# Gated-delta phase: SBUF order of the convolution output, hand-over of the region to the residual prefetch, and Vector-engine order around the last heads

A Trainium2 kernel in raw Bass, reviewed for correctness before it was run.

## The reference

~~~python
import jax, jax.numpy as jnp
from jax import lax
import numpy as np
D_MODEL = 2048
BATCH = 1
SEQ = 256
DEPTH = 2
DEC_BATCH = 8
DEC_SEQ = 8
PAST_LEN = 2048
PAGE_SIZE = 128
N_MIXERS = 2
N_DELTA_LAYERS = (DEPTH + 1) // N_MIXERS
N_POOL_LAYERS = DEPTH // N_MIXERS
EXPAND = 2
D_INNER = EXPAND * D_MODEL
HEAD_DIM = 128
N_QK_HEADS = D_MODEL // HEAD_DIM
N_V_HEADS = D_INNER // HEAD_DIM
QK_DIM = N_QK_HEADS * HEAD_DIM
CONV_WIDTH = 4
CONV_DIM = 2 * QK_DIM + D_INNER
DELTA_IN_DIM = CONV_DIM + D_INNER + 2 * N_V_HEADS
CHUNK = 64
POOL_WINDOWS = (2, 4, 8, 16)
N_POOL_GROUPS = len(POOL_WINDOWS)
POOL_GROUP_DIM = D_INNER // N_POOL_GROUPS
POOL_BUF = max(POOL_WINDOWS) - 1
NORM_EPS = 1e-6
kernel_name = 'hybrid_gated_delta_pool_decoder_step'
def rmsnorm(x, w):
    xf = x.astype(jnp.float32)
    y = xf * lax.rsqrt(jnp.mean(xf * xf, axis=-1, keepdims=True) + NORM_EPS)
    return (y * w.astype(jnp.float32)).astype(x.dtype)
def l2norm(x):
    return x * lax.rsqrt(jnp.sum(x * x, axis=-1, keepdims=True) + NORM_EPS)
def causal_conv(x, buf, w):
    t = x.shape[1]
    xp = jnp.concatenate([buf.astype(x.dtype), x], axis=1)
    y = w[0] * xp[:, 0:t]
    for j in range(1, CONV_WIDTH):
        y = y + w[j] * xp[:, j:j + t]
    return jax.nn.silu(y), xp[:, -(CONV_WIDTH - 1):].astype(buf.dtype)
def _to_chunks(a, n, c):
    b, t = a.shape[:2]
    a = jnp.pad(a, [(0, 0), (0, n * c - t)] + [(0, 0)] * (a.ndim - 2))
    a = a.reshape((b, n, c) + a.shape[2:])
    return jnp.transpose(a, (1, 0, 3, 2) + tuple(range(4, a.ndim)))
def gated_delta_rule(q, k, v, g, beta, s0):
    b, t, h, _ = q.shape
    dv = v.shape[-1]
    c = min(CHUNK, t)
    n = -(-t // c)
    q, k, v = _to_chunks(q, n, c), _to_chunks(k, n, c), _to_chunks(v, n, c)
    g, beta = _to_chunks(g, n, c), _to_chunks(beta, n, c)
    gc = jnp.cumsum(g, axis=-1)
    diff = gc[..., :, None] - gc[..., None, :]
    incl = jnp.tril(jnp.ones((c, c), dtype=bool))
    strict = jnp.tril(jnp.ones((c, c), dtype=bool), -1)
    decay_incl = jnp.exp(jnp.where(incl, diff, -jnp.inf))
    decay_strict = jnp.where(strict, decay_incl, 0.0)
    kb = k * beta[..., None]
    lmat = jnp.einsum('nbhcd,nbhed->nbhce', kb, k) * decay_strict
    eye = jnp.eye(c, dtype=jnp.float32)
    tmat = lax.linalg.triangular_solve(lmat + eye, jnp.broadcast_to(eye, lmat.shape),
                                       left_side=True, lower=True, unit_diagonal=True)
    u_base = jnp.einsum('nbhce,nbhef->nbhcf', tmat, v * beta[..., None])
    w_dec = jnp.einsum('nbhce,nbhed->nbhcd', tmat, kb * jnp.exp(gc)[..., None])
    qk = jnp.einsum('nbhcd,nbhed->nbhce', q, k) * decay_incl
    qg = q * jnp.exp(gc)[..., None]
    g_last = gc[..., -1]
    kdec = k * jnp.exp(g_last[..., None] - gc)[..., None]
    def step(s, xs):
        u_b, w_c, qg_c, qk_c, kd_c, gl = xs
        u = u_b - jnp.einsum('bhcd,bhde->bhce', w_c, s)
        o = jnp.einsum('bhcd,bhde->bhce', qg_c, s) + jnp.einsum('bhce,bhef->bhcf', qk_c, u)
        s = s * jnp.exp(gl)[..., None, None] + jnp.einsum('bhcd,bhce->bhde', kd_c, u)
        return s, o
    s_final, o = lax.scan(step, s0, (u_base, w_dec, qg, qk, kdec, g_last))
    o = jnp.transpose(o, (1, 0, 3, 2, 4)).reshape(b, n * c, h, dv)[:, :t]
    return o, s_final
def delta_mixer(h, s0, conv_buf, w_in, conv_w, a_log, dt_bias, o_norm_w, w_out):
    b, t, _ = h.shape
    proj = h @ w_in
    qkv, z, beta_raw, a_raw = jnp.split(
        proj, [CONV_DIM, CONV_DIM + D_INNER, CONV_DIM + D_INNER + N_V_HEADS], axis=-1)
    qkv, conv_new = causal_conv(qkv, conv_buf, conv_w)
    q, k, v = jnp.split(qkv.astype(jnp.float32), [QK_DIM, 2 * QK_DIM], axis=-1)
    rep = N_V_HEADS // N_QK_HEADS
    q = jnp.repeat(l2norm(q.reshape(b, t, N_QK_HEADS, HEAD_DIM)) * (HEAD_DIM ** -0.5), rep, axis=2)
    k = jnp.repeat(l2norm(k.reshape(b, t, N_QK_HEADS, HEAD_DIM)), rep, axis=2)
    v = v.reshape(b, t, N_V_HEADS, HEAD_DIM)
    beta = jax.nn.sigmoid(beta_raw.astype(jnp.float32))
    g = -jnp.exp(a_log.astype(jnp.float32)) * jax.nn.softplus(
        a_raw.astype(jnp.float32) + dt_bias.astype(jnp.float32))
    o, s_new = gated_delta_rule(q, k, v, g, beta, s0.astype(jnp.float32))
    o = rmsnorm(o, o_norm_w) * jax.nn.silu(z.astype(jnp.float32).reshape(b, t, N_V_HEADS, HEAD_DIM))
    out = o.reshape(b, t, D_INNER).astype(h.dtype) @ w_out
    return out, s_new.astype(s0.dtype), conv_new
def pool_mixer(h, buf, start_pos, w_in, w_group, scale, w_out):
    b, t, _ = h.shape
    proj = h @ w_in
    u, z = jnp.split(proj, [D_INNER], axis=-1)
    xp = jnp.concatenate([buf.astype(u.dtype), u], axis=1).astype(jnp.float32)
    cs = jnp.pad(jnp.cumsum(xp, axis=1), ((0, 0), (1, 0), (0, 0)))
    end = cs[:, POOL_BUF + 1:POOL_BUF + 1 + t]
    pos = start_pos + jnp.arange(t, dtype=jnp.int32)
    means = []
    for gi, win in enumerate(POOL_WINDOWS):
        sl = slice(gi * POOL_GROUP_DIM, (gi + 1) * POOL_GROUP_DIM)
        start = cs[:, POOL_BUF + 1 - win:POOL_BUF + 1 - win + t, sl]
        cnt = jnp.minimum(pos + 1, win).astype(jnp.float32)[None, :, None]
        means.append((end[..., sl] - start) / cnt)
    pooled = jnp.concatenate(means, axis=-1) - xp[:, POOL_BUF:]
    mixed = jnp.einsum('btgc,gcd->btgd', pooled.reshape(b, t, N_POOL_GROUPS, POOL_GROUP_DIM),
                       w_group.astype(jnp.float32)).reshape(b, t, D_INNER)
    y = mixed * scale.astype(jnp.float32) * jax.nn.silu(z.astype(jnp.float32))
    out = y.astype(h.dtype) @ w_out
    return out, xp[:, -POOL_BUF:].astype(buf.dtype)
def setup_inputs(seed: int = 0) -> dict:
    key = jax.random.key(seed)
    ks = jax.random.split(key, 20)
    f32 = jnp.float32
    nd, npl = N_DELTA_LAYERS, N_POOL_LAYERS
    dt = jnp.exp(jax.random.uniform(ks[7], (nd, N_V_HEADS), f32, np.log(1e-3), np.log(1e-1)))
    return {
        'x_prompt': jax.random.normal(ks[0], (BATCH, SEQ, D_MODEL), f32),
        'x_sample': jax.random.normal(ks[1], (DEC_BATCH, DEC_SEQ, D_MODEL), f32),
        'state_delta': 0.1 * jax.random.normal(ks[2], (nd, DEC_BATCH, N_V_HEADS, HEAD_DIM, HEAD_DIM), f32),
        'cache_conv': jax.random.normal(ks[3], (nd, DEC_BATCH, CONV_WIDTH - 1, CONV_DIM), f32),
        'cache_pool': jax.random.normal(ks[4], (npl, DEC_BATCH, POOL_BUF, D_INNER), f32),
        'norm_w': 1.0 + 0.02 * jax.random.normal(ks[5], (DEPTH, D_MODEL), f32),
        'final_norm_w': 1.0 + 0.02 * jax.random.normal(ks[6], (D_MODEL,), f32),
        'delta_w_in': jax.random.normal(ks[8], (nd, D_MODEL, DELTA_IN_DIM), f32) * D_MODEL ** -0.5,
        'delta_conv_w': jax.random.normal(ks[9], (nd, CONV_WIDTH, CONV_DIM), f32) * CONV_WIDTH ** -0.5,
        'delta_a_log': jnp.log(jax.random.uniform(ks[10], (nd, N_V_HEADS), f32, 1.0, 16.0)),
        'delta_dt_bias': dt + jnp.log(-jnp.expm1(-dt)),
        'delta_o_norm_w': 1.0 + 0.02 * jax.random.normal(ks[11], (nd, HEAD_DIM), f32),
        'delta_w_out': jax.random.normal(ks[12], (nd, D_INNER, D_MODEL), f32) * D_INNER ** -0.5,
        'pool_w_in': jax.random.normal(ks[13], (npl, D_MODEL, 2 * D_INNER), f32) * D_MODEL ** -0.5,
        'pool_w_group': jax.random.normal(ks[14], (npl, N_POOL_GROUPS, POOL_GROUP_DIM, POOL_GROUP_DIM), f32) * POOL_GROUP_DIM ** -0.5,
        'pool_scale': 1.0 + 0.02 * jax.random.normal(ks[15], (npl, D_INNER), f32),
        'pool_w_out': jax.random.normal(ks[16], (npl, D_INNER, D_MODEL), f32) * D_INNER ** -0.5,
    }
def reference(x_prompt, x_sample, state_delta, cache_conv, cache_pool, norm_w, final_norm_w,
              delta_w_in, delta_conv_w, delta_a_log, delta_dt_bias, delta_o_norm_w, delta_w_out,
              pool_w_in, pool_w_group, pool_scale, pool_w_out):
    bp = x_prompt.shape[0]
    s_zero = jnp.zeros((bp,) + state_delta.shape[2:], state_delta.dtype)
    c_zero = jnp.zeros((bp,) + cache_conv.shape[2:], cache_conv.dtype)
    p_zero = jnp.zeros((bp,) + cache_pool.shape[2:], cache_pool.dtype)
    hp, hs = x_prompt, x_sample
    sd_p, cc_p, cp_p, sd_s, cc_s, cp_s = [], [], [], [], [], []
    for i in range(DEPTH):
        j = i // N_MIXERS
        np_in, ns_in = rmsnorm(hp, norm_w[i]), rmsnorm(hs, norm_w[i])
        if i % N_MIXERS == 0:
            ws = (delta_w_in[j], delta_conv_w[j], delta_a_log[j], delta_dt_bias[j],
                  delta_o_norm_w[j], delta_w_out[j])
            op, sp, cp = delta_mixer(np_in, s_zero, c_zero, *ws)
            os_, ss, cs = delta_mixer(ns_in, state_delta[j], cache_conv[j], *ws)
            sd_p.append(sp); cc_p.append(cp); sd_s.append(ss); cc_s.append(cs)
        else:
            ws = (pool_w_in[j], pool_w_group[j], pool_scale[j], pool_w_out[j])
            op, pp = pool_mixer(np_in, p_zero, 0, *ws)
            os_, ps = pool_mixer(ns_in, cache_pool[j], PAST_LEN, *ws)
            cp_p.append(pp); cp_s.append(ps)
        hp = hp + op
        hs = hs + os_
    y_prompt = rmsnorm(hp, final_norm_w)
    y_sample = rmsnorm(hs, final_norm_w)
    new_state_delta_p = jnp.stack(sd_p)
    new_cache_conv_p = jnp.stack(cc_p)
    new_cache_pool_p = jnp.stack(cp_p)
    new_state_delta_s = jnp.stack(sd_s)
    new_cache_conv_s = jnp.stack(cc_s)
    new_cache_pool_s = jnp.stack(cp_s)
    return (y_prompt, y_sample, new_state_delta_p, new_cache_conv_p, new_cache_pool_p,
            new_state_delta_s, new_cache_conv_s, new_cache_pool_s)
_drawn_inputs = setup_inputs
def setup_inputs(seed=0):
    import zlib
    import numpy as np
    out = dict(_drawn_inputs(seed))
    spreads = {}
    factors = {'final_norm_w': 2.789, 'delta_o_norm_w': 4.822, 'pool_scale': 6.801}
    for name, (base, spread) in spreads.items():
        noise = np.random.default_rng([zlib.crc32(name.encode()), seed]).standard_normal(out[name].shape)
        drawn = base * np.exp(spread * noise) if base else spread * noise
        out[name] = __import__('jax').numpy.asarray(drawn.astype(out[name].dtype))
    for name, factor in factors.items():
        out[name] = (out[name] * factor).astype(out[name].dtype)
    return out
~~~

## The kernel before

This version passed the check below.

Parts that the change does not touch are left out, as marked.

~~~python
import concourse.bass as bass
from concourse import mybir
P = 128
NPT, NSEQ, SLEN = 256, 8, 8
T = NPT + NSEQ * SLEN
DM, DI = 2048, 4096
KT = DM // P
NH = DM // P
QKV = 2 * DM + DI
TAPS = 4
SW = SLEN + TAPS - 1
S_AT = NPT + TAPS - 1
CW = S_AT + NSEQ * SW
CV = CW - (TAPS - 1)
WINDOWS = (2, 4, 8, 16)
NG = len(WINDOWS)
PB = max(WINDOWS) - 1
PSW = SLEN + PB
PS_AT = PB + NPT
PW = PS_AT + NSEQ * PSW
EPS = 1e-6
NEG = -1e30
TILE_LEVELS = 5
BL = 32
LEVEL_16 = 4
PK = 4
LEAD = 2
F32, F32R, U8 = mybir.dt.float32, mybir.dt.float32r, mybir.dt.uint8
ALU = mybir.AluOpType
ACT = mybir.ActivationFunctionType
HEADS = 4
OUT_A = HEADS + 12 * NH
POOL = OUT_A + 64
OUT_B = POOL + 40 * NG
EARLY = 6
J_POOL = 16
J_OUT_B = J_POOL + 12 * NG
V_SCALE, V_O = 3 * KT, 5 * KT
GC, NBETA, HBETA, NBE, EGC, DEC = (5 * k for k in range(6))
EGL = 30
EGC_SWAP, NBE_ODD = 50, 52
def build(nc, x_prompt, x_sample, state_delta, cache_conv, cache_pool, norm_w, final_norm_w, delta_w_in,
          delta_conv_w, delta_a_log, delta_dt_bias, delta_o_norm_w, delta_w_out, pool_w_in, pool_w_group,
          pool_scale, pool_w_out, y_prompt, y_sample, new_sd_p, new_cc_p, new_cp_p, new_sd_s, new_cc_s, new_cp_s):
    def place(at, name, shape, dt=F32):
        size = 1 if dt == U8 else 4
        for n in shape:
            size *= n
        t = nc.alloc_sbuf_tensor_at(name, [P] + list(shape), dt, offset=at[0])
        at[0] += (size + 31) // 32 * 32
        return t
    m = [(nc.sbuf_base + 31) // 32 * 32]
    y = list(m)
    xhi = place(m, "xhi", [KT, T], F32R)
    xlo = place(m, "xlo", [KT, T], F32R)
    wraw = place(m, "wraw", [4, PK * 256])
    whi = place(m, "whi", [4, PK * 256], F32R)
    wlo = place(m, "wlo", [4, PK * 256], F32R)
    branch = place(m, "branch", [2 * KT, T])
    ident = place(m, "ident", [P])
    ones = place(m, "ones", [P])
    mask_p = place(m, "mask_p", [P])
    mask_s = place(m, "mask_s", [P])
    level = place(m, "level", [TILE_LEVELS, BL], U8)
    seqmask = place(m, "seqmask", [NSEQ])
    minushalf = place(m, "minushalf", [8])
    vecs = place(m, "vecs", [96])
    convw = place(m, "convw", [NH, 4, TAPS])
    table = place(m, "table", [NH, 53])
    small = place(m, "small", [64])
    shared = m[0]
    a = [shared]
    convin = place(a, "convin", [4, CW])
    zraw = place(a, "zraw", [2, T])
    cc_in = place(a, "cc_in", [P])
    cc_out = place(a, "cc_out", [P])
    tail = place(a, "tail", [4, 32])
    silu = place(a, "silu", [4, CV])
    convout = place(a, "convout", [4, CV])
    gate = place(a, "gate", [2, T])
    samp = place(a, "samp", [4, P])
    k_tok = place(a, "k_tok", [3, P])
    nb = place(a, "nb", [11])
    hb = place(a, "hb", [5])
    vb = place(a, "vb", [5, P])
    dec = place(a, "dec", [5, P])
    e = list(a)
    lmat = place(a, "lmat", [5, P])
    uc = list(a)
    yc = place(a, "yc", [5, BL])
    xc = place(a, "xc", [5, BL])
    p5 = place(a, "p5", [4, BL])
    udm = place(uc, "udm", [4, P])
    a[0] = max(a[0], uc[0])
    amat = place(a, "amat", [5, P])
    a_t = place(a, "a_t", [5, P])
    dec_t = place(a, "dec_t", [5, P])
    hide_p = place(a, "hide_p", [P])
    hide_s = place(a, "hide_s", [P])
    s_s = place(a, "s_s", [NSEQ, 2, P])
    s_p = place(a, "s_p", [2, P])
    up = list(a)
    ud = place(a, "ud", [2, P])
    p6 = place(up, "p6", [4, 64])
    u_m = place(a, "u_m", [3, P])
    dmask = place(a, "dmask", [4])
# ... lines 107 to 171 left out
    ps = nc.alloc_psum_tensor("ps", [P, 8, 512], F32)
    D0, D1, D2, D3 = (ps[:, n, :] for n in (4, 5, 6, 7))
    ht_dram = nc.dram_tensor("ht_save", (P, KT * T), F32, kind="Internal").ap()
    gc_dram = nc.dram_tensor("gc_rows", (NH * 5, P), F32, kind="Internal").ap()
    UNIT = P * P + P
    l_dram = nc.dram_tensor("l_blocks", (5 * UNIT,), F32, kind="Internal").ap()
    x_dram = nc.dram_tensor("x_blocks", (5 * UNIT,), F32, kind="Internal").ap()
# ... lines 179 to 186 left out
    def E(name):
        if name not in sems:
            sems[name] = nc.alloc_semaphore(name)
# ... lines 190 to 194 left out
    ENG = ("pe", "act", "dve", "pool")
    def rounds(eng, n):
        for e in ENG:
            eng.wait_ge(E(f"{e}_round"), n)
    def blocks(v, n):
        return v.rearrange("p (u c) -> p u c", u=n)
    def wide(v, n):
# ... lines 202 to 214 left out
    def q_blocks(half):
        at = half * P + SLEN
        return kq_m[:, at:at + 160].rearrange("p (t c) -> p t c", c=80)[:, :, 0:48].rearrange(
            "p t (x d) -> p t x d", d=24)[:, :, :, 0:SLEN]
    def swapped(v, x):
        return v.rearrange("p u (t x s) -> p u t x s", x=2, s=SLEN)[:, :, :, x, :]
    def half_blocks(v, k, h):
# ... lines 222 to 258 left out
    X_BANKS = (4, 5, 6, 7, 1)
    BY_DVE = (1, 4, 7, 10, 13)
    BY_ACT = tuple(k for k in range(KT) if k not in BY_DVE)
    X_COLS = ((0, 8), (8, KT))
# ... lines 263 to 270 left out
    def delta_sp(sp):
# ... lines 272 to 359 left out
            cache_rows(i)
            for j in range(12):
                if j == 2:
                    sp.wait_ge(E("diff"), i)
                    sp.wait_ge(E("hidden"), i)
                    decays(i)
                if j == 4:
                    cache_store(i - 1)
                if j == 5:
                    states_out(i - 2)
                if j == 9:
                    sp.wait_ge(E("m_in"), i * 16)
                    sp.wait_ge(E("delta_out"), i * 48 - 32)
                    states_in(i - 1)
                if j == 10:
                    strips_back(i)
                head_piece(i, i * 12 + HEADS, j)
        early = ht[:, 0:EARLY, :].rearrange("p k t -> p (k t)")
        for j in range(12 + PK):
            if j == 4:
                cache_store(NH - 1)
            if j == 5:
                states_out(NH - 2)
            if j == 9:
                sp.wait_ge(E("m_in"), NH * 16)
                sp.wait_ge(E("delta_out"), 48 * (NH - 1) + 16)
                states_in(NH - 1)
            if j == 8:
                sp.wait_ge(E("conv"), 16 * NH)
                sp.wait_ge(E("tail"), NH)
                sp.wait_ge(E("gate"), NH)
                sp.dma_start(early, ht_dram[:, 0:EARLY * T]).then_inc(E("ht_in"), 16)
            if j == 10:
                strips_back(NH)
            load(sp, OUT_A + j, j % 4, one_block(j % 4, w_out, PK * (j % 4), 256 * (j // 4)))
        sp.wait_ge(E("cc_dma"), 128 * NH)
        sp.wait_ge(E("ksqs1"), NH)
        sp.dma_start(ht[:, EARLY:KT, :].rearrange("p k t -> p (k t)"), ht_dram[:, EARLY * T:KT * T]
                     ).then_inc(E("ht_in"), 16)
        states_out(NH - 1)
    def delta_pool(pool):
        gp = nc.gpsimd
        for t in (ident, mask_p, tri_p, blk_s):
            gp.memset(t[:], 0.0 if t in (ident, mask_p) else 1.0).then_inc(E("consts"), 1)
        gp.memset(ones[:], 1.0).then_inc(E("consts"), 1)
        gp.memset(minushalf[:], -0.5).then_inc(E("consts"), 1)
        gp.memset(lv[:], 1.0).then_inc(E("consts"), 1)
        gp.memset(seqmask[:], 1.0).then_inc(E("consts"), 1)
        pool.wait_ge(E("consts"), 8)
        def keep_where(out, in_, base, pattern, cm, fill, op=ALU.is_ge):
            return gp.affine_select(out=out, in_=in_, compare_op=op, fill=fill, base=base, pattern=pattern,
                                    channel_multiplier=cm)
        NB = P // SLEN
        keep_where(ident[:], ident[:], 0, [[-1, P]], 1, 1.0, ALU.not_equal).then_inc(E("ident"), 1)
        pool.wait_ge(E("ident"), 1)
        gp.memset(xtok[64:P, 2, :], 0.0).then_inc(E("ident"), 1)
        pool.wait_ge(E("ident"), 2)
        keep_where(tri_p[:], tri_p[:], 0, [[1, P]], -1, 0.0).then_inc(E("consts"), 1)
# ... lines 418 to 433 left out
        for x in range(2):
            gp.tensor_copy(swapped(tri_w[:].rearrange("p (o c) -> p o c", o=1), 1 - x),
                           swapped(tri_s[:].rearrange("p (o c) -> p o c", o=1), x)).then_inc(E("parity"), 1)
        pool.wait_ge(E("parity"), 3)
        gp.tensor_tensor(parity[:, 0:2], pairs[:, 0:2], pairs[:, 2:4], ALU.add).then_inc(E("parity"), 1)
# ... lines 439 to 469 left out
        for h in range(4):
            r = slice(BL * h, BL * h + BL)
            unit = ident[r, BL * h:BL * h + BL].rearrange("p (o c) -> p o c", o=1)
            gp.tensor_copy(pc[r, :, :], unit.to_broadcast([BL, 5, BL])).then_inc(E("consts"), 1)
            pool.wait_ge(E("consts"), 66 + h)
        def decay_hidden(i):
            pool.wait_ge(E("hide"), 3)
            pool.wait_ge(E("dec_landed"), i * 16 + 16)
            if not isinstance(i, int) or i:
                pool.wait_ge(E("at"), i)
            gp.tensor_tensor(dec_t[:, 0:4, :], dec_in[:, 0:4, :], wide_row(hide_p, 4), ALU.add)
            gp.tensor_tensor(dec_t[:, 4, :], dec_in[:, 4, :], hide_s[:], ALU.add).then_inc(E("hidden"), 1)
        pool.wait_ge(E("table"), 1)
        pool.wait_ge(E("c_all"), 1)
# ... lines 484 to 492 left out
        def delta(n, next_hidden):
# ... lines 494 to 502 left out
            pool.wait_ge(E("d_mask"), 2 * n - 1)
            gp.tensor_tensor(dmask[:], dmask[:], cur[:, DEC + 4:DEC + 5].to_broadcast([P, 4]), ALU.mult).then_inc(E("d_mask"), 1)
            pool.wait_ge(E("sums"), n * 2)
            gp.tensor_tensor(small[:, 8:11], small[:, 0:3], minushalf[:, 0:3], ALU.pow).then_inc(E("norms"), 1)
# ... lines 507 to 520 left out
    def delta_act(act):
# ... lines 522 to 577 left out
        def cc_evac(i, bank):
            if loop_of(i):
                act.wait_ge(E("conv"), i * 16)
            act.wait_ge(E("cc_t"), i + 1)
            sc.activation(conv_strips(convin, 0, 4, 0, TAPS - 1),
# ... lines 583 to 592 left out
        def cc_store(i):
            if loop_of(i):
                act.wait_ge(E("cc_dma"), i * 128)
            act.wait_ge(E("cc_o"), i + 1)
            sc.activation(cc_out[:], D3[:, 0:P], ACT.Copy).then_inc(E("cc_out"), 1)
        def decays(n):
            act.wait_ge(E("diff"), n)
            sc.activation(dec[:], dec[:], ACT.Exp).then_inc(E("dec"), 1)
        def decays_turned(n):
            act.wait_ge(E("cur"), n)
            act.wait_ge(E("hidden"), n)
            for u in range(5):
                last = sc.activation(dec_t[:, u, :], dec_t[:, u, :], ACT.Exp, scale=-1.0, bias=ngc[:, u:u + 1])
            last.then_inc(E("dec_t"), 1)
        def silus(i, between=None):
            if loop_of(i):
                act.wait_ge(E("ksqs1"), i)
            act.wait_ge(E("conv"), i * 16 + 16)
            sc.activation(silu[:, 0:2, :], convout[:, 0:2, :], ACT.Tanh, scale=0.5).then_inc(E("tanh"), 1)
            sc.activation(silu[:, 2:4, :], convout[:, 2:4, :], ACT.Tanh, scale=0.5).then_inc(E("tanh"), 1)
            if between:
                between()
            act.wait_ge(E("silu"), i + 1)
            sc.activation(samp[:, 1, :].rearrange("p (o b s) -> p o b s", o=2, b=NSEQ),
                          sample_cols(1, 2).to_broadcast([P, 2, NSEQ, SLEN]), ACT.Copy)
# ... lines 618 to 627 left out
        def delta(n, split, cached, store, next_silus, tail_next, behind_squares=None, last=False):
# ... lines 629 to 635 left out
            for u in range(3):
                done = sc.activation(sq_tok[:, P * u:P * u + P], D1[:, P * u:P * u + P], ACT.Square,
                                     accum_out=small[:, 57 + u:58 + u])
            done.then_inc(E("squares"), 1)
            act.wait_ge(E("qkv_ps"), n * 3)
            for u in range(3):
                done = sc.activation(sq_tok[:, 384 + P * u:384 + P * u + P], ps[:, 2, P * u:P * u + P], ACT.Square,
                                     accum_out=small[:, 54 + u:55 + u])
            done.then_inc(E("squares"), 1)
            act.wait_ge(E("z_evac"), n)
            sc.activation(gate[:], zraw[:], ACT.Tanh, scale=0.5).then_inc(E("z_tanh"), 1)
            if last:
                split(1)
# ... lines 649 to 683 left out
            for k in range(LEVEL_16, TILE_LEVELS + 1):
                if k == TILE_LEVELS:
                    act.wait_ge(E("lp5"), n)
                    sc.activation(p5[:], blocks(D0[:, 0:P], 4), ACT.Copy).then_inc(E("p5"), 1)
                    split(8)
                act.wait_ge(E("lxt"), n * 2 - 5 + k)
# ... lines 690 to 707 left out
            act.wait_ge(E("u_ps"), n * 2 - 1)
            sc.activation(u_m[:], blocks(D1[:, 0:384], 3), ACT.Copy).then_inc(E("u_sb"), 1)
            tail_next()
            scaled(8, 12)
# ... lines 712 to 714 left out
            elif n > 1:
                act.wait_ge(E("delta_out"), 48 * n - 32)
            sc.activation(s_p[:], blocks(D0[:, 0:256], 2), ACT.Copy).then_inc(E("s0"), 1)
            split(10)
            store()
            act.wait_ge(E("u_ps"), n * 2)
            sc.activation(u_m[:, 0:2, :], blocks(D2[:, 0:256], 2), ACT.Copy).then_inc(E("u_sb"), 1)
            scaled(12, 16).then_inc(E("s_scaled"), 1)
            act.wait_ge(E("o_all"), n)
# ... lines 724 to 765 left out
    def delta_dve(dve):
# ... lines 767 to 814 left out
        dve.wait_ge(E("row_ps"), 3)
        v.tensor_copy(rb[:], D3[:, 0:T]).then_inc(E("rms_row"), 1)
        dve.wait_ge(E("rms_row"), 2)
        dve.wait_ge(E("w_used"), 4)
# ... lines 819 to 823 left out
        v.tensor_copy(gtail[:], gates[:, 2, :]).then_inc(E("g_in"), 1)
        def evacuate(at, i, used, name):
            dve.wait_ge(E("w_used"), used)
            dve.wait_ge(E("conv_zero"), 1)
# ... lines 828 to 838 left out
        def v_evac(i):
            evacuate(2, i, i * 12 + (HEADS + 8), "v_evac")
        def z_evac(i):
            dve.wait_ge(E("z_half"), i + 1)
            if not isinstance(i, int) or i > 0:
                dve.wait_ge(E("gate"), i)
            v.tensor_tensor(zraw[:, 0, :], ps[:, 0, 0:T], rb[:], ALU.mult).then_inc(E("z_low"), 1)
            dve.wait_ge(E("w_used"), i * 12 + (HEADS + 12))
            v.tensor_tensor(zraw[:, 1, :], ps[:, 1, 0:T], rb[:], ALU.mult).then_inc(E("z_evac"), 1)
        def conv_weights(i):
            v.tensor_copy(cwcur[:], convw[:, bass.ds(i, 1), :, :].rearrange("p h q t -> p (h q) t")).then_inc(E("next"), 1)
        def decay_rows(i):
            v.tensor_copy(gc_next[:], table[:, bass.ds(i, 1), GC:GC + 5].rearrange("p h c -> p (h c)")
                          ).then_inc(E("next"), 1)
        def conv(i, half, j):
            done = i * 16 + 8 * half
            if j == 0:
# ... lines 856 to 859 left out
            for q in range(2 * half, 2 * half + 2):
                if j == 0:
                    ins = v.tensor_scalar(convout[:, q, :], convin[:, q, 0:CV], cwcur[:, q, 0:1], None, ALU.mult)
                else:
                    dve.wait_ge(E("conv"), done + (2 * (j - 1) + q % 2 + 1))
                    ins = v.scalar_tensor_tensor(convout[:, q, :], convin[:, q, j:j + CV], cwcur[:, q, j:j + 1],
                                                 convout[:, q, :], ALU.mult, ALU.add)
                ins.then_inc(E("conv"), 1)
        def put(col0, src):
            v.tensor_copy(table[:, :, col0:col0 + 4].rearrange("p h (v c) -> p h v c", v=2),
# ... lines 870 to 880 left out
        dve.wait_ge(E("rows_in"), 64)
        v.tensor_tensor(gy[:], graw[:, :, 32:64], gvec[:, 1:2, :].to_broadcast([P, 3, 32]), ALU.add).then_inc(E("g_in"), 1)
        split_lo(dve, HEADS + 7, 3)
        dve.wait_ge(E("g_act"), 5)
# ... lines 885 to 920 left out
        dve.wait_ge(E("g_vec"), 7)
        v.tensor_scalar(blocks(gct[:], NH), table[:, :, GC:GC + 5], -1.0, None, ALU.mult).then_inc(E("g_vec"), 1)
        for j in range(2, TAPS):
            conv(0, 0, j)
# ... lines 925 to 946 left out
        def silus(i):
# ... lines 948 to 950 left out
            v.scalar_tensor_tensor(silu[:, 2:4, :], silu[:, 2:4, :], 1.0, convout[:, 2:4, :], ALU.add, ALU.mult
                                   ).then_inc(E("silu"), 1)
        def delta(n, d, split, conv_next, weights_next, decays_next, silus_next, qk_next, v_next, z_next, early_low=None,
                  low=None):
# ... lines 955 to 963 left out
            dve.wait_ge(E("cur"), n)
            dve.wait_ge(E("squares"), n * 2 - 1)
            v.tensor_scalar(small[:, 3:6], small[:, 57:60], 4 * EPS, None, ALU.add).then_inc(E("sums"), 1)
            v.tensor_copy(k_tok[:], blocks(D1[:, 0:384], 3)).then_inc(E("k_tok"), 1)
            dve.wait_ge(E("sums"), n * 2 - 1)
            v.reciprocal(small[:, 21:24], small[:, 3:6]).then_inc(E("r2"), 1)
# ... lines 970 to 973 left out
                v.tensor_tensor(scaled[:, :, 2 * half:2 * half + 2], betas[:, :, 2 * half:2 * half + 2],
                                small[:, 21:23].rearrange("p (o c) -> p o c", o=1).to_broadcast([P, 2, 2]), ALU.mult)
            v.tensor_scalar(scaled[:, :, 4], betas[:, :, 4], small[:, 23:24], None, ALU.mult).then_inc(E("nb"), 1)
            dve.wait_ge(E("kk_ps"), n)
            dve.wait_ge(E("dec"), n)
            dve.wait_ge(E("nb"), n)
            for u in range(5):
                kk = D2[:, 256 * (u % 2) + P:256 * (u % 2) + 256]
                if u < 4:
                    v.scalar_tensor_tensor(lmat[:, u, :], kk, nb[:, u:u + 1], dec[:, u, :], ALU.mult, ALU.mult)
                else:
                    v.scalar_tensor_tensor(blocks(lmat[:, u, :], 2),
                                           D3[:, 64:P].rearrange("p (o c) -> p o c", o=1).to_broadcast([P, 2, 64]),
                                           nb[:, u:u + 1], blocks(dec[:, u, :], 2), ALU.mult, ALU.mult).then_inc(E("l_mat"), 1)
            v.tensor_scalar(nb[:, 10:11], cur[:, NBE_ODD:NBE_ODD + 1], small[:, 23:24], None, ALU.mult).then_inc(E("nb_odd"), 1)
            if low:
                low(2)
            dve.wait_ge(E("qkv_ps"), n * 3 - 1)
            dve.wait_ge(E("hb"), n)
            v.tensor_tensor(vb[:, 0:4, :], blocks(D0, 4), wide(hb[:, 0:4], 4), ALU.mult)
            v.tensor_scalar(vb[:, 4, :], D3[:, 384:512], hb[:, 4:5], None, ALU.mult)
            dve.wait_ge(E("squares"), n * 2)
            v.tensor_scalar(small[:, 0:3], small[:, 54:57], float(P), 4 * P * EPS, ALU.mult, ALU.add).then_inc(E("sums"), 1)
            if low:
                split(1)
                low(3)
            split(2)
            dve.wait_ge(E("dec_t"), n)
            for q in range(2):
                v.tensor_tensor(a_t[:, 2 * q:2 * q + 2, :], blocks(D2, 2)[:, :, 0:P], dec_t[:, 2 * q:2 * q + 2, :], ALU.mult)
            for x in range(2):
                last = v.tensor_tensor(swapped(blocks(a_t[:, 4, :], 2), 1 - x),
                                       swapped(D3[:, 0:64].rearrange("p (o c) -> p o c", o=1), x).to_broadcast(
                                           [P, 2, NSEQ // 2, SLEN]), swapped(blocks(dec_t[:, 4, :], 2), x), ALU.mult)
            last.then_inc(E("at"), 1)
            dve.wait_ge(E("z_tanh"), n)
            v.scalar_tensor_tensor(gate[:], gate[:], 1.0, zraw[:], ALU.add, ALU.mult).then_inc(E("gate"), 1)
            split(3)
            x8 = n16[0:40, :].rearrange("p (d y) -> p d y", y=136)[:, :, 0:128].rearrange("p d (r c) -> p d r c", c=16)
            dve.wait_ge(E("m_in"), n * 16)
            for m in range(1, 7):
                if m > 1:
                    dve.wait_ge(E("x16"), n * 17 - 18 + 2 * m)
                prod = t16[0:40, 0:2 * (7 - m) * m].rearrange("p (d r c) -> p d r c", d=2, c=m)
                v.tensor_tensor(prod, x8[:, :, m + 1:8, m:m + 1].to_broadcast([40, 2, 7 - m, m]),
                                x8[:, :, m:m + 1, 0:m].to_broadcast([40, 2, 7 - m, m]), ALU.mult).then_inc(E("x16"), 1)
                if m == 1:
                    v.tensor_copy(n16[0:40, 0:256:17], ones[0:40, 0:16]).then_inc(E("x16"), 1)
                dve.wait_ge(E("x16"), n * 17 - 17 + 2 * m)
                v.tensor_tensor(x8[:, :, m + 1:8, 0:m], x8[:, :, m + 1:8, 0:m], prod, ALU.add).then_inc(E("x16"), 1)
            x16 = n16[0:40, 0:256].rearrange("p (r c) -> p r c", c=16)
            terms = t16[0:40, :].rearrange("p (r c k) -> p r c k", c=8, k=8)
            half = h16[0:40, :].rearrange("p (r c) -> p r c", c=8)
            low = x16[:, 8:16, 0:8]
            def rows_by_columns(left, right):
                v.tensor_tensor(terms, left.rearrange("p r (o k) -> p r o k", o=1).to_broadcast([40, 8, 8, 8]),
                                right.rearrange("p k (o c) -> p o c k", o=1).to_broadcast([40, 8, 8, 8]), ALU.mult
                                ).then_inc(E("x16"), 1)
            dve.wait_ge(E("x16"), n * 17 - 4)
            rows_by_columns(low, x16[:, 0:8, 0:8])
            dve.wait_ge(E("x16"), n * 17 - 3)
            v.tensor_reduce(half, terms, mybir.AxisListType.X, ALU.add).then_inc(E("x16"), 1)
            dve.wait_ge(E("x16"), n * 17 - 2)
            rows_by_columns(x16[:, 8:16, 8:16], half)
            dve.wait_ge(E("x16"), n * 17 - 1)
            v.tensor_reduce(low, terms, mybir.AxisListType.X, ALU.add).then_inc(E("x16"), 1)
            split(4)
            qk_next()
            conv_next(0, 0)
            conv_next(0, 1)
            split(5)
            dve.wait_ge(E("x_in"), n * 64)
            v.transpose(yc[:], xc[:]).then_inc(E("y3"), 1)
            conv_next(0, 2)
            conv_next(0, 3)
            split(6)
            for k in range(LEVEL_16, TILE_LEVELS + 1):
                units = 4
                if k < TILE_LEVELS:
                    dve.wait_ge(E("c_all"), 1)
                    dve.wait_ge(E(f"lp{k}"), n)
                    v.copy_predicated(half_blocks(pc[:, 0:units, :], k, 1),
                                      level[:, k:k + 1, 0:16].rearrange("p o (j b) -> p o j b", b=1 << k).to_broadcast(
                                          [P, units, 16 >> k, 1 << k]), packed(D0, units, k)).then_inc(E(f"p{k}"), 1)
                else:
                    dve.wait_ge(E("x4"), n)
                    v.tensor_copy(xm[0:BL, :, 0:BL], xc[0:BL, 0:4, :])
                    v.tensor_copy(xm[BL:64, :, BL:64], xc[BL:64, 0:4, :])
                if k < TILE_LEVELS:
                    split(3 + k)
                if k == 4:
                    dve.wait_ge(E("ksqs_ps"), n)
                    dve.wait_ge(E("rqe"), n)
                    dve.wait_ge(E("nb_odd"), n)
                    v.scalar_tensor_tensor(vb[:, 4, :], D3[:, 256:384], nb[:, 9:10], vb[:, 4, :], ALU.mult, ALU.add
                                           ).then_inc(E("r4"), 1)
                    v.tensor_scalar(o_m[:, 4, :], D3[:, 256:384], small[:, 30:31], None, ALU.mult).then_inc(E("o4"), 1)
                    dve.wait_ge(E("r4"), 2 * n - 1)
                    v.scalar_tensor_tensor(vb[:, 4, :], D3[:, 384:512], nb[:, 10:11], vb[:, 4, :], ALU.mult, ALU.add
# ... lines 1073 to 1083 left out
                else:
                    dve.wait_ge(E("lx"), n)
                    v.tensor_copy(xm[BL:64, :, 0:BL], blocks(D2[BL:64, 0:P], 4)).then_inc(E("x5"), 1)
                    split(8)
            v_next()
# ... lines 1089 to 1092 left out
            dve.wait_ge(E("d_mask"), 2 * n)
            v.tensor_tensor(udm[:], u_m[:, 2:3, :].to_broadcast([P, 4, P]), wide(dmask[:], 4), ALU.mult).then_inc(E("udm"), 1)
            dve.wait_ge(E("au_ps"), n * 2 - 1)
            dve.wait_ge(E("o4"), 2 * n)
# ... lines 1097 to 1116 left out
            v.scalar_tensor_tensor(o_m[:, 1:4:2, :], blocks(D0[:, 0:256], 2), small[:, 9:10], o_m[:, 1:4:2, :], ALU.mult, ALU.add
                                   ).then_inc(E("o_all"), 1)
            dve.wait_ge(E("sp_ps"), n * 2)
            for q in range(2):
                last = v.scalar_tensor_tensor(s_p[:, q, :], s_p[:, q, :], cur[:, EGL + 2 + q:EGL + 3 + q],
                                              D1[:, P * q:P * q + P], ALU.mult, ALU.add)
            last.then_inc(E("sp_final"), 1)
            def states(q):
                dve.wait_ge(E("ss_ps"), n)
                h = q % 2
                w = s_s[:, 4 * h:4 * h + 4, q // 2, :]
                v.tensor_tensor(w, blocks((D0, D1, D2, D3)[q], 4), w, ALU.add).then_inc(E("ss_sum"), 1)
            conv_next(1, 3)
            dve.wait_ge(E("osq"), n * 5)
            v.tensor_scalar(small[:, 24:29], small[:, 48:53], 1.0 / P, EPS, ALU.mult, ALU.add).then_inc(E("osum_sb"), 1)
            split(10)
            if early_low:
                early_low(0)
            dve.wait_ge(E("s_scaled"), n)
            states(0)
            states(1)
            dve.wait_ge(E("ro"), n)
            v.tensor_tensor(o_m[:], o_m[:], wide(small[:, 32:37], 5), ALU.mult).then_inc(E("on"), 1)
            states(2)
            states(3)
            if early_low:
                early_low(1)
            else:
                silus_next()
            z_next()
            dve.wait_ge(E("pe_round"), n + 1)
            b = branch[:, bass.ds(d * 2, 2), :]
            v.scalar_tensor_tensor(b[:, :, 0:NPT], blocks(D0, 2), vecs[:, V_O:V_O + 1], gate[:, :, 0:NPT], ALU.mult, ALU.mult)
            for h in range(2):
                for x in range(2):
                    last = v.scalar_tensor_tensor(swapped(b[:, h:h + 1, NPT:T], x)[:, 0],
                                                  swapped(D1[:, 64 * h:64 * h + 64].rearrange("p (o c) -> p o c", o=1), 1 - x)[:, 0],
                                                  vecs[:, V_O:V_O + 1], swapped(gate[:, h:h + 1, NPT:T], x)[:, 0],
                                                  ALU.mult, ALU.mult)
            last.then_inc(E("dve_round"), 1)
            if early_low:
                silus_next()
            split(11)
        v_evac(0)
        for j in range(TAPS):
            conv(0, 1, j)
            if j == 1:
                split_lo(dve, HEADS + 11, 3)
        split_lo(dve, HEADS + 12, 0)
        silus(0)
        split_lo(dve, HEADS + 13, 1)
        decay_exponents(0)
        z_evac(0)
        v.tensor_copy(small[:, 62:63], ones[:, 0:1]).then_inc(E("dve_round"), 1)
        def head_tables(i):
            conv_weights(i)
            decay_rows(i)
        with dve.Fori(1, NH - 1) as i:
            delta(i, i - 1, lambda j, i=i: split_lo(dve, i * 12 + (HEADS + LEAD + j), (LEAD + j) % 4),
                  lambda half, j, i=i: conv(i, half, j), lambda i=i: head_tables(i), lambda i=i: decay_exponents(i),
                  lambda i=i: silus(i), lambda i=i: qk_evac(i), lambda i=i: v_evac(i), lambda i=i: z_evac(i))
        def last_z():
            z_evac(NH - 1)
            dve.wait_ge(E("z_evac"), NH)
            for pair in range(2):
                v.tensor_copy(small[:, 14 + pair:15 + pair], ones[:, 0:1]).then_inc(E(f"free{pair}"), 1)
        i = NH - 1
        delta(i, i - 1, lambda j: split_lo(dve, i * 12 + (HEADS + LEAD + j), (LEAD + j) % 4),
              lambda half, j: conv(i, half, j), lambda: head_tables(i), lambda: decay_exponents(i), lambda: silus(i),
              lambda: qk_evac(i), lambda: v_evac(i), last_z, early_low=branch_lo)
        def early_job(j):
            dve.wait_ge(E("w_used"), OUT_A + 4 * j + 4)
            dve.wait_ge(E("ht_in"), 16)
            tiles = ht[:, 2 * j:2 * j + 2, :]
            v.tensor_tensor(tiles, ps[:, 2 * (j % 2):2 * (j % 2) + 2, 0:T], tiles, ALU.add).then_inc(E(f"free{j % 2}"), 1)
        def out_split(j):
            split_lo(dve, OUT_A + LEAD + j, (LEAD + j) % 4)
            if j in (5, 9):
                early_job(j // 4 - 1)
        delta(NH, NH - 1, out_split, lambda half, j: None, lambda: None, lambda: None, lambda: None, lambda: None,
              lambda: None, lambda: None, low=branch_lo)
        early_job(2)
    def delta_pe(pe):
# ... lines 1200 to 1240 left out
        def first_piece(n, free):
# ... lines 1242 to 1246 left out
            last.then_inc(E("w_used"), 1)
        def project(i, at, count):
            for p in range(at, at + count):
                job, k = p // KT, p % KT
# ... lines 1251 to 1255 left out
                if k == 0 and not isinstance(i, int):
                    pe.wait_ge(E(("z_evac", "v_evac", "qk_evac")[job]), i if job < 2 else i + 1)
                if k == 0 and not isinstance(i, int) and job == 1:
                    pe.wait_ge(E("squares"), i * 2)
                if k == 0 and isinstance(i, int) and job == 2:
                    pe.wait_ge(E("qk_evac"), 1)
# ... lines 1262 to 1276 left out
        def cache_out(i):
            pe.wait_ge(E("tail"), i + 1)
            pe.wait_ge(E("ident"), 1)
            tr(D3[:, 0:P], tail[:].rearrange("p n c -> p (n c)"), ident[:]).then_inc(E("cc_o"), 1)
        project(0, 0, 8)
        pe.wait_ge(E("rows_in"), 64)
# ... lines 1283 to 1311 left out
        one(D2[:, 192:224], tri_w[:], gg[:, 2, :])
        one(D3[:, 0:256], ones[0:64, :], gsb[0:64, :, :].rearrange("p b h -> p (b h)")).then_inc(E("g_pe"), 1)
        project(0, 28, 4)
        pe.wait_ge(E("g_vec"), 8)
# ... lines 1316 to 1322 left out
        pe.wait_ge(E("cc_out"), 1)
        one(D2[:, 0:1], ident[:], ones[:, 0:1]).then_inc(E("pe_round"), 1)
        def delta(n, fill, first, cached_landed, cached_in, cached_out, cached_gone):
            fill(first)
# ... lines 1327 to 1351 left out
            G = [(slice(h, h + BL), h) for h in range(0, P, BL)]
            def states_part(part):
                if part == 0:
                    pe.wait_ge(E("at"), n)
                    pe.wait_ge(E("kq_m"), n)
                    pe.wait_ge(E("state_landed"), n * 32)
# ... lines 1358 to 1429 left out
            one(D1[:, 0:256], k_t[1], sp2)
            one(D1[:, 256:512], silu[:, 0, P:2 * P], sp2).then_inc(E("ksqs1"), 1)
            cached_out()
            fill(1)
# ... lines 1434 to 1479 left out
        def beside_last():
            at = [0]
            def fill(count):
                count = 48 - at[0] if count is None else count
                for p in range(at[0], at[0] + count):
# ... lines 1485 to 1490 left out
                    if k == 0:
                        pe.wait_ge(E(f"free{job % 2}"), job // 2 + 1)
                        if job == 1:
                            pe.wait_ge(E("squares"), NH * 2)
                    if k % PK == 0:
                        pe.wait_ge(E("w_lo"), OUT_A + p // PK + 1)
# ... lines 1497 to 1539 left out
    Y_BANKS = (5, 6, 7, 2, 3)
    Y_ORDER = tuple((g, 2 * s + t) for s in range(2) for g in (2, 0, 1) for t in range(2))
# ... lines 1542 to 1742 left out
    def mix_sp(sp):
        sp.dma_start(new_cp_s[0, :, 0:PB - SLEN, :], cache_pool[0, :, SLEN:PB, :]).then_inc(E("cp_dma"), 16)
        cp = cache_pool[0].rearrange("b r c -> (b r) c")
        for gi in range(NG):
            base = POOL + 40 * gi
            wg = pool_w_group[0, gi].rearrange("(k p) c -> p k c", p=P)
            def cached_and_z(t):
                sp.wait_ge(E("cp_t"), t + (4 * gi + 1))
                sp.dma_start(cp_in[0:NSEQ * PB, :], cp[:, bass.ds(t * 256 + 1024 * gi, 256)]).then_inc(E("cp_landed"), 16)
                for pc in range(4):
                    load(sp, t * 8 + (base + 4 + pc), pc, one_block(pc, pw_in, PK * pc, z_cols(gi, t)))
# ... lines 1754 to 1771 left out
    def mix_act(act):
# ... lines 1773 to 1775 left out
        def cached_out(t, gi):
            g4 = 4 * gi
            act.wait_ge(E("cp_o"), t + (g4 + 1))
            act.wait_ge(E("cp_dma"), t * 32 + (32 * g4 - 16))
            sc.activation(cp_out[0:79, :], D2[0:79, 0:256], ACT.Copy).then_inc(E("cp_out"), 1)
            act.wait_ge(E("cp_out"), t + (g4 + 1))
            c = bass.ds(t * 256 + (1024 * gi - 256), 256)
            act.dma_start(new_cp_s[0, :, PB - SLEN:PB, c], cp_out[0:64, :]).then_inc(E("cp_dma"), 16)
            act.dma_start(new_cp_p[0, 0, :, c], cp_out[64:79, :]).then_inc(E("cp_dma"), 16)
        def tile(gi, t):
# ... lines 1786 to 1792 left out
            sc.activation(pool_strips(ubuf, 0, PB), blocks(D1[:, 0:256], 2)[:, :, 0:NSEQ * PB].rearrange(
                "p n (b r) -> p n b r", b=NSEQ), ACT.Copy).then_inc(E("strips"), 1)
            split(3)
            if gi == 0 and isinstance(t, int):
# ... lines 1797 to 1993 left out
_INS = ("x_prompt", "x_sample", "state_delta", "cache_conv", "cache_pool", "norm_w", "final_norm_w", "delta_w_in",
        "delta_conv_w", "delta_a_log", "delta_dt_bias", "delta_o_norm_w", "delta_w_out", "pool_w_in", "pool_w_group",
        "pool_scale", "pool_w_out")
_OUTS = ((1, NPT, DM), (NSEQ, SLEN, DM), (1, 1, 2 * NH, P, P), (1, 1, TAPS - 1, QKV), (1, 1, PB, DI),
         (1, NSEQ, 2 * NH, P, P), (1, NSEQ, TAPS - 1, QKV), (1, NSEQ, PB, DI))
def kernel(**inputs):
# ... lines 2000 to 2005 left out
    for name in _INS:
        a = _np.ascontiguousarray(inputs[name])
        arrays[f"in_{name}_dram"] = a
        args.append(nc.dram_tensor(f"in_{name}_dram", a.shape, _mybir.dt.from_np(a.dtype), kind="ExternalInput").ap())
    for i, shape in enumerate(_OUTS):
        args.append(nc.dram_tensor(f"out_{i}_dram", shape, _mybir.dt.float32, kind="ExternalOutput").ap())
# ... lines 2012 to 2015 left out
~~~

## The change

The residual stream saved in DRAM is brought back over convolution buffers while the last delta head still runs. Placing `convout` directly behind `convin` makes the first prefetched part overlap only buffers that die early, so the prefetch no longer has to wait for the gate. The last head can then start the 16x16 block inverses first and compute the masked scores and gate afterwards. SiLU for the last head and the z evacuation of head 0 also move earlier on the Vector engine.

~~~diff
--- before.py
+++ after.py
@@ -70,14 +70,14 @@
     small = place(m, "small", [64])
     shared = m[0]
     a = [shared]
     convin = place(a, "convin", [4, CW])
+    convout = place(a, "convout", [4, CV])
     zraw = place(a, "zraw", [2, T])
     cc_in = place(a, "cc_in", [P])
     cc_out = place(a, "cc_out", [P])
     tail = place(a, "tail", [4, 32])
     silu = place(a, "silu", [4, CV])
-    convout = place(a, "convout", [4, CV])
     gate = place(a, "gate", [2, T])
     samp = place(a, "samp", [4, P])
     k_tok = place(a, "k_tok", [3, P])
     nb = place(a, "nb", [11])
@@ -383,12 +383,11 @@
             if j == 9:
                 sp.wait_ge(E("m_in"), NH * 16)
                 sp.wait_ge(E("delta_out"), 48 * (NH - 1) + 16)
                 states_in(NH - 1)
-            if j == 8:
-                sp.wait_ge(E("conv"), 16 * NH)
+                sp.wait_ge(E("silu"), NH)
                 sp.wait_ge(E("tail"), NH)
-                sp.wait_ge(E("gate"), NH)
+                sp.wait_ge(E("squares"), 2 * NH)
                 sp.dma_start(early, ht_dram[:, 0:EARLY * T]).then_inc(E("ht_in"), 16)
             if j == 10:
                 strips_back(NH)
             load(sp, OUT_A + j, j % 4, one_block(j % 4, w_out, PK * (j % 4), 256 * (j // 4)))
@@ -997,18 +996,22 @@
             if low:
                 split(1)
                 low(3)
             split(2)
-            dve.wait_ge(E("dec_t"), n)
-            for q in range(2):
-                v.tensor_tensor(a_t[:, 2 * q:2 * q + 2, :], blocks(D2, 2)[:, :, 0:P], dec_t[:, 2 * q:2 * q + 2, :], ALU.mult)
-            for x in range(2):
-                last = v.tensor_tensor(swapped(blocks(a_t[:, 4, :], 2), 1 - x),
-                                       swapped(D3[:, 0:64].rearrange("p (o c) -> p o c", o=1), x).to_broadcast(
-                                           [P, 2, NSEQ // 2, SLEN]), swapped(blocks(dec_t[:, 4, :], 2), x), ALU.mult)
-            last.then_inc(E("at"), 1)
-            dve.wait_ge(E("z_tanh"), n)
-            v.scalar_tensor_tensor(gate[:], gate[:], 1.0, zraw[:], ALU.add, ALU.mult).then_inc(E("gate"), 1)
+            def scores():
+                dve.wait_ge(E("dec_t"), n)
+                for q in range(2):
+                    v.tensor_tensor(a_t[:, 2 * q:2 * q + 2, :], blocks(D2, 2)[:, :, 0:P], dec_t[:, 2 * q:2 * q + 2, :], ALU.mult)
+                for x in range(2):
+                    last = v.tensor_tensor(swapped(blocks(a_t[:, 4, :], 2), 1 - x),
+                                           swapped(D3[:, 0:64].rearrange("p (o c) -> p o c", o=1), x).to_broadcast(
+                                               [P, 2, NSEQ // 2, SLEN]), swapped(blocks(dec_t[:, 4, :], 2), x), ALU.mult)
+                last.then_inc(E("at"), 1)
+                dve.wait_ge(E("z_tanh"), n)
+                v.scalar_tensor_tensor(gate[:], gate[:], 1.0, zraw[:], ALU.add, ALU.mult).then_inc(E("gate"), 1)
+            final = low
+            if not final:
+                scores()
             split(3)
             x8 = n16[0:40, :].rearrange("p (d y) -> p d y", y=136)[:, :, 0:128].rearrange("p d (r c) -> p d r c", c=16)
             dve.wait_ge(E("m_in"), n * 16)
             for m in range(1, 7):
@@ -1037,8 +1040,10 @@
             rows_by_columns(x16[:, 8:16, 8:16], half)
             dve.wait_ge(E("x16"), n * 17 - 1)
             v.tensor_reduce(low, terms, mybir.AxisListType.X, ALU.add).then_inc(E("x16"), 1)
             split(4)
+            if final:
+                scores()
             qk_next()
             conv_next(0, 0)
             conv_next(0, 1)
             split(5)
@@ -1140,11 +1145,13 @@
             states(2)
             states(3)
             if early_low:
                 early_low(1)
+                z_next()
+                silus_next()
             else:
                 silus_next()
-            z_next()
+                z_next()
             dve.wait_ge(E("pe_round"), n + 1)
             b = branch[:, bass.ds(d * 2, 2), :]
             v.scalar_tensor_tensor(b[:, :, 0:NPT], blocks(D0, 2), vecs[:, V_O:V_O + 1], gate[:, :, 0:NPT], ALU.mult, ALU.mult)
             for h in range(2):
@@ -1153,10 +1160,8 @@
                                                   swapped(D1[:, 64 * h:64 * h + 64].rearrange("p (o c) -> p o c", o=1), 1 - x)[:, 0],
                                                   vecs[:, V_O:V_O + 1], swapped(gate[:, h:h + 1, NPT:T], x)[:, 0],
                                                   ALU.mult, ALU.mult)
             last.then_inc(E("dve_round"), 1)
-            if early_low:
-                silus_next()
             split(11)
         v_evac(0)
         for j in range(TAPS):
             conv(0, 1, j)
@@ -1164,10 +1169,10 @@
                 split_lo(dve, HEADS + 11, 3)
         split_lo(dve, HEADS + 12, 0)
         silus(0)
         split_lo(dve, HEADS + 13, 1)
+        z_evac(0)
         decay_exponents(0)
-        z_evac(0)
         v.tensor_copy(small[:, 62:63], ones[:, 0:1]).then_inc(E("dve_round"), 1)
         def head_tables(i):
             conv_weights(i)
             decay_rows(i)
~~~

## The check

The check is the build for the chip, then a run in the instruction-level simulator with its race detector on. The run must end, and the outputs must be finite and agree with the reference within bounds. The ways it can end:

A. it passes
B. a data race: two accesses to the same memory (SBUF, PSUM or DRAM) that nothing orders, a PSUM bank conflict among them
C. a semaphore race: a wait that different increments can meet, or an increment or clear that is not ordered with a wait and can change what the wait sees
D. deadlock or hang: instructions wait on each other for ever, whether the build finds the cycle, the simulator stops, or the run times out
E. NaN or inf turns up in an output or on the way
F. wrong values: finite, but they differ from the reference by more than the check allows
G. a read of memory that was never written or still holds another tile's data, or an access out of bounds
H. the build refuses the kernel: no space, an operand or instruction that the hardware rules do not allow, or a check of the builder such as low-precision accumulation
I. the chip stops the program with an error

## The review, before the run

**Layout.** `T` = 320, `CW` = 347 and `CV` = 344.
- After the change, relative to `shared`: `convin` 0–5568, `convout` 5568–11072, `zraw` 11072–13632, `cc_in`/`cc_out`/`tail` up to 15168, `silu` 15168–20672.
- `gate` starts at 20672 in both versions, so later buffers and the `e`, `uc` and `up` overlays do not move.
- The old waits imply that `ht` starts at `shared`. The early load is 6·320·4 = 7680 bytes; `ht` ends at 20480.

**Early load.** It covers `convin` and the first 2112 bytes of `convout`; it no longer covers `zraw`.
- `convin` is read by the convolution and the tail copy. `convout` is read by ACT's Tanh and the DVE SiLU multiply.
- `silu` ≥ NH follows the second multiply of `silus(NH-1)`. That lies behind Tanh and all 16·NH convolution steps, so dropping the `conv` wait is safe. `tail` ≥ NH stays.
- `squares` ≥ 2·NH covers scratch `sq_tok`, which apparently lives in one of these buffers. ACT increments it twice per head, so 2·NH is exact.
- `conv_next` is empty in `delta(NH)`, so no convolution step writes `convout` again.

**Late load.** It now covers all of `zraw`, and SP no longer waits for `gate`. Its last direct wait is `ksqs1` ≥ NH.
- That increment sits on a product with `sp2`, the state after chunk one.
- The state needs `u`, which needs the finished inverse and hence DVE's later `xm` and `x5` work. All of that follows `scores()` in the DVE stream.
- The gate multiply itself waited for `z_tanh`. Both readers of `zraw` are therefore ordered through the chain.

**Python names.** `low` is rebound to `x16[:, 8:16, 0:8]`, but `final = low` is taken first. `scores()` runs exactly once per call, so `at` and `gate` still count one per head.

**Delayed `scores()` in the last head.** D2 and D3 are still held until `at`, because PE's `states_part(0)` waits for `at` ≥ n. Pool's `decay_hidden` has no further head to prepare. Nothing in the x16 chain reads `a_t` or `gate`; it needs only `m_in`.

The new risk is a cycle through the weight slots.
- `split(3)` and `split(4)` now precede `at`. They write pieces `OUT_A+5` and `OUT_A+6` into four-slot buffers.
- They should therefore need `w_used` ≥ `OUT_A+2` and `OUT_A+3`: 12 fill steps consumed before PE stops at `at`. Previously `at` needed only `split(2)`, or 4 steps.
- The PE fill counts are not visible. ACT's high split must also not sit behind a state product.
- Evidence for enough fills: `states_part(0)` also waits for `state_landed`. SP issues that 1 MiB load only after `m_in`, so the PE schedule likely covers a long gap there. In the loop, `qk_next` right after `split(4)` needs a whole 16-step job.
- Of the weight splits, piece `OUT_A+2` needs only `split(0)`. Job 0 uses banks already released by `last_z`. The 12 steps are therefore likely reachable.

This is the place that deserves the least trust.

**SP order.** The early load moves to j = 9. Before it, load 8 needs `split(2)`, and `m_in`, `silu` and `squares` all precede `split(4)`. `early_job(0)` waits for `ht_in` only in `split(5)`, so no cycle appears. `strips_back` at j = 10 needs the slot freed by `split(3)`, which is already past.

**SiLU before the output stage at n = NH-1.** It waits for Tanh, which needs `ksqs1` ≥ NH-1 and `conv` ≥ 16·NH, both met. The loop already uses SiLU before `pe_round`. Early jobs use branch tiles 0–15 only, so they do not rely on the last `dve_round`. The next Tanh into `gate` still follows PE's token products, which reuse D0/D1 and so should be held behind `dve_round`.

**`z_evac(0)` before `decay_exponents(0)`.** It waits for `w_used` ≥ 16, whose low splits are already issued. No visible PE wait needs the exponents first.

**Numerics.** The arithmetic and operands are unchanged.

Chances: A 0.70, B 0.09, C 0.01, D 0.13, E 0.01, F 0.03, G 0.01, H 0.01, I 0.01.

Forecast: A

## The result

The version passed the check. It also gave the right result on a Trainium2 chip.

## An earlier try

An earlier version of this change failed with a data race:

~~~text
RaceCondition: Single-core race (core 0)
READ(dec_t_87) without proper synchronization with prior op WRITE(dec_t_87) which is Pool instruction #102, but this READ is only synchronized with Pool instructions through #96.
Prior Instruction I-1920 :  PL TensorTensor wait:S[at]>=R[Pool_Pool_delta_pool_fori_1886_i_snap_1889] out=[dt.float32@dec_t_87_set:[[640, 128], [1, 512]]] in=[dt.float32@dec_in_101_set:[[640, 128], [1, 512]], dt.float32@hide_p_88_set:[[128, 128], [0, 4], [1, 128]]] op=AluOpType.add 
Current Instruction I-4139 : DVE TensorTensor wait:S[dec_t]>=R[DVE_DVE_delta_dve_fori_3977_i_snap_3980] out=[dt.float32@a_t_86_set:[[640, 128], [1, 256]]] in=[dt.float32@ps_set+3072:[[4096, 128], [256, 2], [1, 128]], dt.float32@dec_t_87_set:[[640, 128], [1, 256]]] op=AluOpType.mult 
~~~

From that version to this one:

~~~diff
--- before.py
+++ after.py
@@ -1002,19 +1002,20 @@
                 for q in range(2):
                     v.tensor_tensor(a_t[:, 2 * q:2 * q + 2, :], blocks(D2, 2)[:, :, 0:P], dec_t[:, 2 * q:2 * q + 2, :], ALU.mult)
                 for x in range(2):
                     last = v.tensor_tensor(swapped(blocks(a_t[:, 4, :], 2), 1 - x),
                                            swapped(D3[:, 0:64].rearrange("p (o c) -> p o c", o=1), x).to_broadcast(
                                                [P, 2, NSEQ // 2, SLEN]), swapped(blocks(dec_t[:, 4, :], 2), x), ALU.mult)
                 last.then_inc(E("at"), 1)
                 dve.wait_ge(E("z_tanh"), n)
                 v.scalar_tensor_tensor(gate[:], gate[:], 1.0, zraw[:], ALU.add, ALU.mult).then_inc(E("gate"), 1)
-            if not low:
+            final = low
+            if not final:
                 scores()
             split(3)
             x8 = n16[0:40, :].rearrange("p (d y) -> p d y", y=136)[:, :, 0:128].rearrange("p d (r c) -> p d r c", c=16)
             dve.wait_ge(E("m_in"), n * 16)
             for m in range(1, 7):
                 if m > 1:
                     dve.wait_ge(E("x16"), n * 17 - 18 + 2 * m)
                 prod = t16[0:40, 0:2 * (7 - m) * m].rearrange("p (d r c) -> p d r c", d=2, c=m)
                 v.tensor_tensor(prod, x8[:, :, m + 1:8, m:m + 1].to_broadcast([40, 2, 7 - m, m]),
@@ -1034,19 +1035,19 @@
             dve.wait_ge(E("x16"), n * 17 - 4)
             rows_by_columns(low, x16[:, 0:8, 0:8])
             dve.wait_ge(E("x16"), n * 17 - 3)
             v.tensor_reduce(half, terms, mybir.AxisListType.X, ALU.add).then_inc(E("x16"), 1)
             dve.wait_ge(E("x16"), n * 17 - 2)
             rows_by_columns(x16[:, 8:16, 8:16], half)
             dve.wait_ge(E("x16"), n * 17 - 1)
             v.tensor_reduce(low, terms, mybir.AxisListType.X, ALU.add).then_inc(E("x16"), 1)
             split(4)
-            if low:
+            if final:
                 scores()
             qk_next()
             conv_next(0, 0)
             conv_next(0, 1)
             split(5)
             dve.wait_ge(E("x_in"), n * 64)
             v.transpose(yc[:], xc[:]).then_inc(E("y3"), 1)
             conv_next(0, 2)
             conv_next(0, 3)
~~~

## Which parts matter

Each of these was run through the same check:

- the change without its part at lines 79 to 79 (from `convout = place(a, "convout", [4, CV])`) of the kernel before: was refused by the build ("AssertionError: SBUF tensor xm_108 [228352, 229376) overlaps the runtime-reserved last 8 bytes [229368, 229376) of each SBUF partition; it must end at or below offset 229368 /   line 2018, in kernel: build(nc, *args) /   line 121, in build: xm = place(a, "xm", [4, 64])")

## Why

The riskiest places are the deferred `scores()`, the prefetch over a re-ordered region, and the new position of `at` behind two weight splits.

**Running `scores()` once per head.**
- Inside `delta`, the parameter `low` is rebound by `low = x16[:, 8:16, 0:8]`, between the two places that may call `scores()`. The passing version takes `final = low` first and tests `final` both times, so `at` and `gate` each rise by one per head.
- The earlier try tested `if not low:` and later `if low:`. In a loop head `low` arrives as None, so the first test called `scores()`. After the rebinding, the second test saw an access pattern and called it again.
- `at` then rose by two in every head but the last. Pool's `pool.wait_ge(E("at"), i)` guards the overwrite of `dec_t` for head i+1. For i = 1 the first of head 1's two calls already met it, while the second call still had to read `dec_t`. For i = 2 it was met before head 2's reads.
- The race report fits: Pool writes `dec_t` behind `S[at]`, and the DVE multiply into `a_t` reads it, ordered only with older Pool work. The three lines with `final` are the whole difference between that try and the pass.
- The repeat would also have applied `gate = (gate + 1) * zraw` twice. No run reached a value comparison with it.

**Early prefetch.**
- The load is 6·320·4 = 7680 bytes per partition. With `ht` at `shared`, which the left-out lines would confirm, it covers `convin` (0–5568) and the first 2112 bytes of `convout` (5568–11072).
- `sp.wait_ge(E("silu"), NH)` stands behind the last SiLU multiply. That multiply follows ACT's Tanh, which waits for `i * 16 + 16` convolution steps, so the dropped `conv` wait is implied. `tail` covers the copy out of `convin`, and `squares` at 2·NH matches two increments per head.
- In the old order, bytes 5568–8128 were `zraw`, whose last reader is the gate multiply. Keeping that order while dropping the `gate` wait would have let the load, which ends at 7680, overwrite most of `zraw` before that read (not run).

**Late prefetch.** It now covers all of `zraw` (11072–13632) with no direct wait on `gate`. Its last direct wait is `ksqs1` at NH, raised by a product with `sp2`; the weight loads before it on SP, whose waits are left out, may order it as well. By the review's chain, that state depends on DVE work issued after `scores()`. Some links lie in left-out lines; the clean race check is the evidence that the accesses are ordered.

**Weight slots against `at`.** On DVE, `split(3)` and `split(4)` now stand before the `at` increment of the last head. On PE, `states_part(0)` waits for `at`. If PE reached that wait before releasing the slots those splits need, the two would wait for ever. The run ended, so the fills come early enough; their counts are not visible.

**The run with a part left out.** Keeping both `convout` placements adds 5504 bytes, and `xm` then ends at 229376, over the limit of 229368. This shows the old placement had to go for space. It says nothing about ordering.

**Not settled.** No run isolates the moved `z_evac(0)`, the earlier `silus_next()`, or any one of the three waits. The race report does not say which head or which of the two calls it caught.

## On a chip

The result states that this version also gave the right values on a Trainium2 chip, so for that run nothing stayed open. It does not show that orders carried through long chains, such as the late load behind `ksqs1`, hold under every timing; for those the evidence is the race detector's pass and the code.

## The review in hindsight

The forecast was right. The deciding step was the paragraph on Python names: "`low` is rebound to `x16[:, 8:16, 0:8]`, but `final = low` is taken first", with the conclusion that `at` and `gate` "still count one per head". The earlier try failed at exactly that place.

The layout arithmetic for the early load was also sound, and it explains why the early load no longer needs the `gate` wait.

The place named as deserving the least trust, the weight slots before `at`, turned out safe. The review worked it out as far as the printed lines allow and kept a moderate chance for a deadlock.

One small weakness is the late-load paragraph. It gives the chain from `ksqs1` back to the gate multiply as settled, though several links are in lines left out; an explicit mark of inference would have been fairer.

## What to carry to other kernels

When a block of code is moved under a condition that is tested twice, check whether the tested name is rebound between the tests. A second call doubles every semaphore increment in the block, and a counted wait elsewhere can then open early. When a buffer is moved so that a wait can be dropped, recompute in bytes which buffers the incoming load covers, and name the last reader and writer of each and the wait that still covers them.
